# A change to a kernel

A Trainium2 kernel in raw Bass. Each change is traced through the code before it is run; then its result is given, and at the end why.

## The inputs

From the reference program:

~~~python
D_MODEL = 1024
BATCH = 1
SEQ = 512
DEPTH = 1
CHUNK = 64
D_MIX = D_MODEL
SSD_WIDTH = D_MIX // 2
ATTN_WIDTH = D_MIX - SSD_WIDTH
SSD_HEAD_DIM = 64
SSD_HEADS = SSD_WIDTH // SSD_HEAD_DIM
SSD_GROUPS = 2
SSD_HPG = SSD_HEADS // SSD_GROUPS
SSD_STATE = 128
SSD_CONV = 4
SSD_CHUNK = CHUNK
XBC_DIM = SSD_WIDTH + 2 * SSD_GROUPS * SSD_STATE
ATTN_HEAD_DIM = 64
ATTN_HEADS = ATTN_WIDTH // ATTN_HEAD_DIM
LEFT_CHUNKS = 8
BAND = (LEFT_CHUNKS + 1) * CHUNK
MAX_REL = 128
N_REL = 2 * MAX_REL + 1
FFN_DIM = 2816
FFN_CONV = 3
ADA_DIM = 6 * D_MODEL
IN_SIZES = (SSD_WIDTH, XBC_DIM, SSD_HEADS, ATTN_WIDTH, ATTN_WIDTH, ATTN_WIDTH)
IN_DIM = sum(IN_SIZES)
IN_SPLITS = [int(v) for v in np.cumsum(IN_SIZES)[:-1]]
EPS = 1e-6
N_HEADS_ATTN = 8
N_KV_HEADS = 2
HEAD_DIM_ATTN = 64
ATTN_GROUP = N_HEADS_ATTN // N_KV_HEADS
WINDOW = 128
ATTN_BLOCK = WINDOW
N_REL_BUCKETS = 32
REL_MAX_DISTANCE = 128
N_HEADS_MLSTM = 4
HEAD_DIM_MLSTM = 128
MLSTM_CHUNK = 64
CONV_WIDTH = 5
N_GROUPS = 4
def setup_inputs(seed=0):
    out = dict(first_inputs(seed))
    for name, value in second_inputs(seed + 1).items():
        if name != "x":
            out[name + "_2"] = value
    return out
def setup_inputs(seed=0):
    import zlib
    import numpy as np
    out = dict(_drawn_inputs(seed))
    spreads = {}
    factors = {'norm1_g_2': 2.852,
     'attn_q_gain_2': 8.0,
     'attn_k_gain_2': 8.0,
     'attn_sink_2': 8.0,
     'mlstm_conv_b_2': 62.773,
     'mlstm_out_gain_2': 24.881,
     'merge_b_2': 21.411,
     'b_router_expert_2': 15.778,
     'norm2_g_2': 8.0,
     'b_router_group_2': 6.636}
    for name, (base, spread) in spreads.items():
        noise = np.random.default_rng([zlib.crc32(name.encode()), seed]).standard_normal(out[name].shape)
        drawn = base * np.exp(spread * noise) if base else spread * noise
        out[name] = __import__('jax').numpy.asarray(drawn.astype(out[name].dtype))
    for name, factor in factors.items():
        out[name] = (out[name] * factor).astype(out[name].dtype)
    return out
~~~

## The kernel

This version passes the check below. Parts that the changes do not touch are left out, as marked.

~~~python
import math
from contextlib import ExitStack
import numpy as np
import concourse.bass as bass
from concourse import mybir
F32 = mybir.dt.float32
I32 = mybir.dt.int32
U32 = mybir.dt.uint32
ALU = mybir.AluOpType
ACT = mybir.ActivationFunctionType
AX = mybir.AxisListType.X
ds = bass.ds
P = 128
T = 512
NT = T // P
D = 1024
KD = D // P
# ... lines 18 to 27 left out
BUCKETS = 32
MH = 4
E = 32
EF = 512
CAP = 64
# ... lines 33 to 35 left out
COLS = {}
# ... lines 37 to 43 left out
ROWP = {}
# ... lines 45 to 50 left out
def bucket_runs():
    half, exact = BUCKETS // 2, BUCKETS // 4
# ... lines 53 to 57 left out
    runs, s = [], 0
# ... lines 59 to 63 left out
def two_blocks(nc, a, out, dbg=None, stop="end"):
    ctx = ExitStack()
    with ctx:
# ... lines 67 to 70 left out
        bank = [ctx.enter_context(nc.psum_tensor(f"bank{i}", [P, 512], F32)) for i in range(8)]
        SLOT = 4096
        ring = [sb(f"slot{i}", [P, SLOT]) for i in range(4)]
        upper = sb("upper", [P, 2 * SLOT])
        xT = sb("xT", [P, KD, T])
        hT = sb("hT", [P, KD, T])
        W = 16896
        arena = sb("arena", [P, W])
        cols = sb("cols", [P, NCOL])
        rows = sb("rows", [P, NROW])
        ident = sb("ident", [P, P])
        ones = sb("ones", [P, P])
        tri = sb("tri", [P, P])
        trib = sb("trib", [P, P])
        tris = sb("tris", [P, P])
        block1 = sb("block1", [P, P])
        fold = sb("fold", [P, 32])
        w_rt = sb("w_rt", [P, KD, 36])
# ... lines 89 to 96 left out
        def view(base, at, *shape):
            n = int(np.prod(shape))
            v = base[:, at:at + n]
            if len(shape) == 1:
                return v
            if len(shape) == 2:
                return v.rearrange("p (a b) -> p a b", b=shape[1])
            return v.rearrange("p (a b c) -> p a b c", b=shape[1], c=shape[2])
        sm_at = [0]
        def sm(*shape):
            at = sm_at[0]
# ... lines 108 to 110 left out
        def col(name, i=0, n=1):
            at, w = COLS[name]
            return cols[:, at + i:at + i + n]
        def row(name, i=0, n=None):
            at, w = ROWP[name]
# ... lines 116 to 163 left out
        sq2 = view(upper, 4096, 5, T)
        Wm2 = (view(arena, 0, NT, T), view(arena, 8240, NT, T))
        hm = view(upper, 6656, NT, P)
        rowv = view(arena, 3584, T)
# ... lines 168 to 174 stand in the diff
        pickb = view(arena, 8704, NT, P)
        wpick = view(arena, 9728, NT, P)
        pickO = (view(arena, 9728, NT, CAP), view(arena, 9984, NT, CAP))
        xsO = view(arena, 15936, KD, CAP)
# ... lines 179 to 181 left out
        sg = view(arena, 11264, EF)
        hE = view(arena, 11776, EF)
        ysb = view(arena, 12288, D)
        ws = [ring[0], ring[1], ring[2], ring[3], upper[:, 0:SLOT], upper[:, SLOT:2 * SLOT]]
        ws += [arena[:, SLOT:2 * SLOT], hT.rearrange("p k t -> p (k t)"), xT.rearrange("p k t -> p (k t)")]
        def slot(i, k, n):
            return ws[i][:, 0:k * n].rearrange("p (k n) -> p k n", n=n)
# ... lines 189 to 202 left out
        esk = sm(4)
        ssq = sm(4)
        rsq = sm(4)
# ... lines 206 to 214 left out
        one = sm(1)
# ... lines 216 to 223 left out
        names = """ld_cols ld_x ld_x2 sq_x ld_rows ld_small ld_tab e1_rdy bias1 bias2
        consts zeroed cact_rdy cwide_rdy ada_used ada_row ada_full mod_rdy h_part
        nsq nsum nvar nroot h_raw sq_part sq_sum
        dense_full act_free dve_free pads wide_full wide_row fold_full dt_raw
        s_full s_bias p_max p_exp p_norm pt_full pt_ev o_full o_ev
        conv_rdy conv_silu lx_rdy lx_exp alog_exp dta a_full a_rdy a_exp at_rdy e2_rdy row_var row_root
        xs_full xs_ev b_full b_ev cb_full cb_rdy r_full seg_rdy seg_exp mt_rdy xd_rdy y_full y_rdy y_sq y_nrm yt_full yt_ev h_upd
        up_full up_first up_g up_silu up_free up_seq up_sum up_s dn_full dn_free
# ... lines 232 to 240 stand in the diff
        gath = [sem(f"gathered{i}") for i in range(2)]
        owners, home = [], []
        def groups(n, who, banks=(0, 1, 2, 3)):
            first = len(owners)
            owners.extend(who[i % len(who)] for i in range(n))
            home.extend(banks[(first + i) % len(banks)] for i in range(n))
# ... lines 247 to 256 left out
        G_VA = groups(1, "V")
# ... lines 258 to 274 left out
        G_WO2 = groups(8, "V")
        def emptied(g):
            who = owners[g]
            return (S["act_free"] if who == "A" else S["dve_free"]), owners[:g + 1].count(who)
# ... lines 279 to 283 left out
        R = {}
# ... lines 285 to 297 left out
        slot_i = smi[:, 32:40]
# ... lines 299 to 302 left out
        mn = sb("mn", [P, 2 * P])
# ... lines 304 to 310 left out
        UPS = (0, 1, 5, 6, 3, 4, 2)
# ... lines 312 to 314 left out
        def up_quarter(u, p):
            at = UPS.index(p)
            return bank[4 * u + at // 2][:, (at % 2) * 256:(at % 2 + 1) * 256]
        XBANK = (0, 1, 2, 4)
        DIR = (slice(0, 4), slice(HD, HD + 4))
# ... lines 320 to 348 left out
        def _(sp):
            def load(tag, i, src, after=None):
                if after is not None:
                    sp.wait_ge(*after)
                sp.dma_start(ws[i][:, 0:src.shape[1]], src).then_inc(landed[i], 16)
                loads[i] += 1
                arrived[tag] = (landed[i], 16 * loads[i])
# ... lines 356 to 359 left out
            for n, name in enumerate(("ld_x", "ld_x2")):
                sp.dma_start(xT[:, 4 * n:4 * n + 4, :], x_in[:, 4 * n:4 * n + 4, :]).then_inc(S[name], 16)
# ... lines 362 to 386 left out
            if on("ffn"):
# ... lines 388 to 395 left out
                with sp.Fori(1, 5) as i:
                    for j in range(2):
                        sp.wait_ge(S["up_full"], i * 28 + (14 * j - 14))
                        sp.dma_start(ws[j][:, :], wu[ds(i * (2 * P) + j * P, P), :]).then_inc(landed[j], 16)
# ... lines 400 to 408 left out
            if on("ffn"):
                with sp.Fori(1, 4) as i:
                    for j in range(2):
                        sp.wait_ge(S["dn_full"], i * 2 + (j - 1))
                        sp.dma_start(ws[2 + j][:, 0:FFN], wd[ds(i * (2 * P) + j * P, P), :]).then_inc(landed[2 + j], 16)
# ... lines 414 to 420 left out
            if on("merge"):
# ... lines 422 to 427 left out
                load("wo2_0", 2, slab(a["w_out_2"], 0), dense(BA[7] + 1))
                load("wo2_1", 1, slab(a["w_out_2"], 1), dense(GM[3] + 1))
            if on("end"):
                wg, wu, wd = a["w_expert_gate_2"], a["w_expert_up_2"], a["w_expert_down_2"]
                def gate_of(e):
                    return wg[ds(e * P, P), :]
                def up_of(e):
# ... lines 435 to 453 stand in the diff
                        sp.dma_start(ws[7][:, :], up_of(e)).then_inc(S["ov_w"], 16)
                        sp.dma_start(ws[8][:, :], down_of(e)).then_inc(S["ov_w"], 16)
                        sp.wait_ge(S["ov_step"], i * OVS + 10)
# ... lines 457 to 466 stand in the diff
                    sp.wait_ge(S[used], i * 3 + (r // 6 + 1))
                    sp.dma_start(ws[at][:, :], of(i * 6 + (2 * ((r + 9) // 6) + (r + 9) % 2)))\
                      .then_inc(landed[at], 16)
                with sp.Fori(0, 4) as i:
# ... lines 471 to 474 left out
                for t in range(NT):
                    sp.wait_ge(S["comb"], LAST.index((t, 1)) + 1)
                    sp.dma_start(out[t * P:(t + 1) * P, :], xtok[:, t, :]).then_inc(S["out_st"], 16)
                sp.wait_ge(S["out_st"], 16 * NT)
            if dbg is not None:
                sp.wait_ge(S["vseq"], dbg["v"]) if dbg.get("v") else None
        @block.tensor
        def _(pe):
            def full_k(bk, lhs, rhs, n_k=KD, sl=None):
                dst = bank[bk][:, :] if sl is None else sl
# ... lines 485 to 489 left out
            def free(g):
                before = [i for i in range(g) if home[i] == home[g]]
                if before:
                    pe.wait_ge(*emptied(before[-1]))
            def feature(g, w, c0, src=None, parts=None):
                src = hT if src is None else src
# ... lines 496 to 500 left out
                ins.then_inc(S["dense_full"], 1)
            def token(g, w, t):
                free(g)
                full_k(home[g], lambda k: hT[:, k, t * P:(t + 1) * P], lambda k: w[:, k, :]).then_inc(S["dense_full"], 1)
# ... lines 505 to 538 left out
            def attention(items, first, q_of, k_of, v_of, nblk, pT, between, ready=None, room=None):
# ... lines 540 to 559 left out
                def values(j):
# ... lines 561 to 567 left out
                    dst = bank[2 + (x // 8) % 2]
# ... lines 569 to 632 left out
            if on("ssd"):
# ... lines 634 to 684 left out
                def cb(half):
# ... lines 686 to 690 left out
                    for c in range(2 * half, 2 * half + 2):
                        ch = slice(c * P, (c + 1) * P)
                        for g in range(2):
                            at = (c % 2) * 256 + g * P
# ... lines 695 to 697 left out
                def decays(c):
# ... lines 699 to 703 left out
                    for e in range(4):
                        for b, r in enumerate(ROWS8):
                            at = r.start + 4 * b + e
# ... lines 707 to 802 left out
            if on("ffn"):
# ... lines 804 to 807 left out
                def product(j, u, p):
                    w, sums = slot(j, KD, 512), Sw[j]
                    a_, g_ = slice(u * P, u * P + P), slice(256 + u * P, 256 + u * P + P)
                    lhs, rhs = ((w[:, 0:4, a_], h_quarter(0, 0)), (w[:, 4:8, a_], h_quarter(1, 0)),
# ... lines 812 to 866 left out
            if on("proj2"):
# ... lines 868 to 874 left out
                for t in range(NT):
                    ins = full_k(0, lambda k: hT[:, k, t * P:(t + 1) * P], lambda k: wkv[:, k, P:2 * P],
                                 sl=bank[home[G_VA]][:, t * P:(t + 1) * P])
# ... lines 878 to 901 left out
            if on("att2"):
# ... lines 903 to 940 left out
                def k2(h, k0, n):
                    po, kv = HD * (h % 2), h // 4
                    src = qaT[:, 4, :] if kv == h % 2 else kaS
# ... lines 944 to 962 left out
            if on("mlstm"):
# ... lines 964 to 997 left out
                pe.wait_ge(*emptied(G_OM + 2))
                pe.wait_ge(*emptied(G_OM + 3))
                pe.wait_ge(*emptied(G_MK))
                def spread(h):
                    if h:
                        pe.wait_ge(S["w_exp"], 8 * h)
                    for d in range(2):
                        at = DIR[d].start + h
# ... lines 1006 to 1014 left out
                def sums_of(x):
# ... lines 1016 to 1019 left out
                    for t in range(NT):
                        js = list(range(t + 1)) if d == 0 else list(range(t, NT))
                        dst = bank[2 + t // 2][:, (t % 2) * (P + 1):(t % 2 + 1) * (P + 1)]
# ... lines 1023 to 1026 left out
                def turn_head(h):
                    pe.wait_ge(S["hm_fin"], h + 1)
                    for half in range(2):
                        if h or half:
                            pe.wait_ge(S["hmt_ev"], 2 * h + half)
# ... lines 1032 to 1056 left out
            if on("merge"):
# ... lines 1058 to 1067 left out
                pe.wait_ge(S["hmt_ev"], 2 * MH)
                pe.wait_ge(S["w_rdy"], 32)
                come("wm")
                for m in range(KD):
                    for _ in branch(BM[m], slot(0, 4, D), m, ymT):
# ... lines 1073 to 1112 stand in the diff
                    for f in range(4):
                        k = 4 * (x % 2) + f
                        ins = pe.transpose(bank[XBANK[x % 4]][:, f * P:(f + 1) * P], xT[:, k, (x // 2) * P:(x // 2 + 1) * P],
                                           ident[:, :])
# ... lines 1117 to 1132 stand in the diff
                    return ins
                def pick_rows(x, n):
                    for f in range(4):
                        c = slice((4 * x + f) * P, (4 * x + f + 1) * P)
                        for t in range(NT):
                            ins = pe.matmul(bank[x][:, f * P:f * P + n], xtok[:, t, c], pick[:, t, 0:n],
                                            start=(t == 0), stop=(t == NT - 1))
                    ins.then_inc(S["xt_full"], 1)
                def turn_inner():
                    for f in range(4):
# ... lines 1143 to 1154 stand in the diff
                    else:
                        pe.wait_ge(S["pick_rdy"], E // 2 + 1)
                        for t in range(NT):
                            ins = pe.transpose(bank[5][:, t * P:(t + 1) * P], wpick[:, t, :], ident[:, :])
# ... lines 1159 to 1163 left out
                    for b in range(2):
                        pe.wait_ge(landed[at[4 + b][0]], at[4 + b][1])
                    pe.wait_ge(S["ht_ev"], p + 1)
# ... lines 1167 to 1172 left out
                pe.wait_ge(S["xk_ev"], 2 * NT)
                pe.wait_ge(S["ov_step"], 1)
                n_more = pe.value_load(smi[0:1, 40:41], min_val=0, max_val=OVB)
                def block_of(i):
                    with pe.If(n_more > i):
                        pe.wait_ge(S["ov_step"], i * OVS + 2)
# ... lines 1179 to 1182 left out
                        ins.then_inc(S["ov_step"], 1)
                        pe.wait_ge(S["ov_w"], i * 48 + 48)
                        pe.wait_ge(S["ov_step"], i * OVS + 4)
# ... lines 1186 to 1188 left out
                        ins.then_inc(S["ov_step"], 1)
                        pe.wait_ge(S["ov_step"], i * OVS + 7)
                        for f in range(4):
                            ins = pe.transpose(bank[4][:, f * P:(f + 1) * P], hE[:, f * P:(f + 1) * P], ident[:, :])
                        ins.then_inc(S["ov_step"], 1)
                        pe.wait_ge(S["ov_step"], i * OVS + 9)
                        w = slot(8, 4, D)
                        for half in range(2):
                            ins = full_k(0, lambda k: hET[:, k, 0:CAP], lambda k: w[:, k, half * 512:(half + 1) * 512], n_k=4,
                                         sl=bank[6 + half][0:CAP, :])
# ... lines 1199 to 1204 stand in the diff
                pick_rows(1, P)
                pair(0, [placed(0, c) for c in range(6)], first=True)
                with pe.Fori(0, 4) as i:
                    for q in range(1, 4):
# ... lines 1209 to 1211 left out
                pe.wait_ge(S["xt_ev"], E + 1)
                for n, (t, half) in enumerate(LAST):
                    pe.wait_ge(S["yy_ev"], E // 2 + half)
                    pe.matmul(bank[n][:, :], wpT[:, t, :], ysb[:, half * 512:(half + 1) * 512], start=True, stop=True)\
                      .then_inc(S["add_full"], 1)
        def bmid(v, n):
            return v.unsqueeze(1).to_broadcast([v.shape[0], n, v.shape[1]])
        def blast(v, n):
            return v.unsqueeze(len(v.shape)).to_broadcast(list(v.shape) + [n])
        @block.vector
        def _(ve):
            done = {n: 0 for n in S}
            def tell(ins, name):
                ins.then_inc(S[name], 1)
                done[name] += 1
                return done[name]
            def own(name):
                ve.wait_ge(S[name], done[name])
            def seq(ins):
                tell(ins, "vseq")
                own("vseq")
            def empty(g):
                dst, f = dest[g]
                ve.wait_ge(S["dense_full"], g + 1)
# ... lines 1236 to 1247 left out
            def squares_added(sq, m, part, last):
                ve.wait_ge(S["sq_part"], part)
                ins = ve.tensor_tensor(sq[:, 0, :], sq[:, 0, :], sq[:, m, :], ALU.add)
                if last:
                    tell(ins, "sq_sum")
                else:
                    seq(ins)
# ... lines 1255 to 1497 left out
            if on("ffn"):
# ... lines 1499 to 1513 left out
                t2, t3, t4 = Tq[:, 0:4, :], Tq[:, 4:8, :], Tq[:, 8:12, :]
# ... lines 1515 to 1517 left out
                def slab(n, j, after, nth):
                    sums = after is not None
                    for u in range(2):
                        at = n * 14 + ((8 if sums else 6) if u else 0)
                        q = [up_quarter(u, p) for p in range(7)]
                        def full(*ps):
# ... lines 1524 to 1562 left out
                        dst = actT[:, n * 2 + u, :] if isinstance(n, int) else actT.rearrange("p f t -> p (f t)")[:, ds(at_, T)]
# ... lines 1564 to 1676 left out
            if on("mlstm"):
# ... lines 1678 to 1686 left out
                def gated(m):
                    ve.wait_ge(*emptied(GA[m]))
                    ve.wait_ge(S["dense_full"], BA[m] + 1)
                    tell(ve.tensor_tensor(mgA[:, m, :], mgA[:, m, :], bank[home[BA[m]]][:, :], ALU.mult), "dve_free")
                ve.wait_ge(S["dense_full"], G_MK + 1)
# ... lines 1692 to 1699 left out
                for x in range(2 * MH):
# ... lines 1701 to 1731 left out
                    if d == 1:
# ... lines 1733 to 1735 left out
                        seq(ve.reciprocal(rsq, rsq))
                        for t in range(NT):
                            ins = ve.scalar_tensor_tensor(hm[:, t, :], hm[:, t, :], rsq[:, t:t + 1],
                                                          row("out_gain", h * P, P), ALU.mult, ALU.mult)
                        seq(ins)
                        ve.wait_ge(S["z_sig"], 1)
                        tell(ve.tensor_tensor(hm, hm, omtok[:, :, h * P:(h + 1) * P], ALU.mult), "hm_fin")
# ... lines 1743 to 1748 stand in the diff
                    ve.wait_ge(S["dense_full"], BM[m] + 1)
# ... lines 1750 to 1762 stand in the diff
                seq(ve.tensor_copy(R["io"], io_i))
                seq(ve.tensor_scalar(R["r4"], R["io"][:, 0:4], -1.0, 4.0, ALU.mult, ALU.add))
                seq(ve.tensor_scalar(R["g7"], R["io"][:, 0:7], float(CAP), float(CAP), ALU.mult, ALU.add))
                seq(ve.tensor_scalar(R["bs"], R["io"], -float(CAP), float(CAP * (E - 1)), ALU.mult, ALU.add))
                seq(ve.tensor_scalar(R["t1"], R["io"], float(CAP), None, ALU.mult))
# ... lines 1768 to 1787 stand in the diff
                own("lg_rdy")
                seq(ve.tensor_scalar(R["g1"], R["gs"], 0.0, None, ALU.is_equal))
                seq(ve.tensor_tensor(R["g1"], R["g1"], bmid(R["r4"], NT), ALU.mult))
                seq(ve.tensor_reduce(R["gx"], R["g1"], AX, ALU.max))
                seq(ve.tensor_tensor(R["g1"], R["g1"], blast(R["gx"], 4), ALU.is_equal))
# ... lines 1793 to 1802 left out
                tell(ve.tensor_tensor(R["d"], R["top"][:, :, 1], R["top"][:, :, 0], ALU.subtract), "top_rdy")
                io4 = bmid(R["io"], NT)
                seq(ve.tensor_tensor(R["oh1"], io4, R["ix"][:, :, 0:1].to_broadcast([P, NT, E]), ALU.is_equal))
# ... lines 1806 to 1832 stand in the diff
                            ins = ve.tensor_scalar(dst_[:, t, :], R["row"], R["sl"][:, b, t:t + 1], rsq[:, t:t + 1],
                                                   ALU.is_equal, ALU.mult)
                    ins.then_inc(S["pick_part"], 1)
                    ve.wait_ge(S["pick_part"], i * 2 + 1)
                    ve.tensor_tensor(pick, pick, pickb, ALU.add).then_inc(S["pick_rdy"], 1)
                    if weighted:
                        ve.wait_ge(S["pick_rdy"], i + 1)
                        for t in range(NT):
                            for b, dst_ in enumerate((wpick, pickb)):
                                ins = ve.tensor_scalar(dst_[:, t, :], R["row"], R["sl"][:, b, t:t + 1], wt[:, b, t:t + 1],
                                                       ALU.is_equal, ALU.mult)
                        ins.then_inc(S["pick_part"], 1)
# ... lines 1845 to 1850 stand in the diff
                picks(0)
                ve.memset(hE, 0.0)
                seq(ve.tensor_scalar(R["slo"], R["sl"], float(P - E * CAP), None, ALU.add))
            if on("end"):
                n2 = col("norm2", 0, 8)
                def rows_turned(p):
                    for x in range(2):
                        ve.wait_ge(S["xt_full"], p * 2 + (x + 1))
                        ve.tensor_tensor(xsT[:, 4 * x:4 * x + 4, :], bank[x][:, :].rearrange("p (f t) -> p f t", t=P),
                                         blast(n2[:, 4 * x:4 * x + 4], P), ALU.mult).then_inc(S["xt_ev"], 1)
                def pair(p, first, last):
                    ve.wait_ge(S["sil_rdy"], p + 1)
                    ve.wait_ge(S["uu_full"], p + 1)
                    if not first:
                        ve.wait_ge(S["ht_full"], p)
# ... lines 1866 to 1869 left out
                def block_of(i):
                    with ve.If(n_more > i):
                        ve.wait_ge(S["ov_step"], i * OVS + 1)
                        ve.tensor_scalar(R["be"][0:1, 1, :], R["cin"][0:1, :], 0.0, None, ALU.is_le).then_inc(S["ov_own"], 1)
                        ve.wait_ge(S["ov_own"], i * 5 + 1)
                        ve.tensor_reduce(R["bx"][0:1, 0:1], R["be"][0:1, 1, :], AX, ALU.add).then_inc(S["ov_own"], 1)
                        ve.wait_ge(S["ov_own"], i * 5 + 2)
                        ve.tensor_scalar(R["bx"][0:1, 0:1], R["bx"][0:1, 0:1], float(E - 1), None, ALU.min)\
                          .then_inc(S["ov_own"], 1)
                        ve.wait_ge(S["ov_own"], i * 5 + 3)
# ... lines 1880 to 1883 left out
                                ins = ve.tensor_scalar(pickO[b][:, t, :], R["row"][:, 0:CAP], R["slo"][:, b, t:t + 1],
                                                       rsq[:, t:t + 1], ALU.is_equal, ALU.mult)
                        ins.then_inc(S["ov_own"], 1)
                        ve.wait_ge(S["ov_own"], i * 5 + 4)
                        ve.tensor_scalar(R["slo"], R["slo"], float(-CAP), None, ALU.add).then_inc(S["ov_own"], 1)
                        ve.wait_ge(S["ov_own"], i * 5 + 5)
                        ve.tensor_tensor(pickO[0], pickO[0], pickO[1], ALU.add).then_inc(S["ov_step"], 1)
                        ve.wait_ge(S["ov_step"], i * OVS + 3)
# ... lines 1892 to 1895 left out
                        ins.then_inc(S["ov_step"], 1)
                        ve.wait_ge(S["ov_step"], i * OVS + 6)
                        ve.tensor_tensor(hE[0:CAP, :], sg[0:CAP, :], bank[3][0:CAP, :], ALU.mult).then_inc(S["ov_step"], 1)
# ... lines 1899 to 1902 left out
                ve.wait_ge(S["lg_exp"], 2)
# ... lines 1904 to 1924 left out
                for n, (t, half) in enumerate(LAST):
                    ve.wait_ge(S["add_full"], n + 1)
                    c = slice(half * 512, (half + 1) * 512)
                    tell(ve.tensor_tensor(xtok[:, t, c], xtok[:, t, c], bank[n][:, :], ALU.add), "comb")
        @block.scalar
        def _(ac):
            done = {n: 0 for n in S}
            def act(dst, src, f, name=None, **kw):
                ins = nc.scalar.activation(dst, src, f, **kw)
                if name:
                    ins.then_inc(S[name], 1)
                    done[name] += 1
            def own(name):
                ac.wait_ge(S[name], done[name])
            def empty(g, f=ACT.Copy):
                dst, fac = dest[g]
# ... lines 1941 to 2138 left out
            if on("att2"):
# ... lines 2140 to 2147 left out
                ac.wait_ge(S["zeroed"], 16 * (ROWS - (E - 2) * CAP) // P)
                attention(ATT2, NI, pr2, pr2T, True, between=taken)
                taken(NI)
            if on("mlstm"):
                def sigmoid(g, dst, b):
                    ac.wait_ge(S["dense_full"], g + 1)
# ... lines 2154 to 2167 left out
                def turned(h):
                    for half in range(2):
                        ac.wait_ge(S["hmt_full"], 2 * h + half + 1)
# ... lines 2171 to 2208 left out
                gate_m(5)
                turned(MH - 1)
                gate_m(6)
                gate_m(7)
# ... lines 2213 to 2226 stand in the diff
                    t, half = x // 2, slice((x % 2) * 512, (x % 2 + 1) * 512)
                    ac.wait_ge(S["xk_full"], x + 1)
                    if x == 4:
                        ac.wait_ge(S["lg_rdy"], 1)
                        act(R["ge"], R["gs"], ACT.Exp, "lg_exp")
                    act(xtok[:, t, half], bank[XBANK[x % 4]][:, :], ACT.Copy, "xk_ev")
                ac.wait_ge(S["top_rdy"], 1)
                act(R["ed"], R["d"], ACT.Exp, "lg_exp")
            if on("end"):
                def pair(p, first, last):
# ... lines 2237 to 2240 left out
                    if last:
                        ac.wait_ge(S["xt_full"], E + 1)
                        nc.scalar.activation(wpT.rearrange("p t s -> p (t s)"), bank[5][:, :], ACT.Copy).then_inc(S["xt_ev"], 1)
                    ac.wait_ge(S["ht_full"], p + 1)
                    nc.scalar.activation(hET.rearrange("p k r -> p (k r)"), bank[4][:, :], ACT.Copy).then_inc(S["ht_ev"], 1)
# ... lines 2246 to 2251 left out
                    nc.scalar.activation(ysb[:, 512:D], bank[7][:, :], ACT.Copy).then_inc(S["yy_ev"], 1)
# ... lines 2253 to 2255 left out
                ac.wait_ge(S["ov_step"], 1)
                n_more = ac.value_load(smi[0:1, 40:41], min_val=0, max_val=OVB)
                def block_of(i):
                    with ac.If(n_more > i):
                        ac.wait_ge(S["ov_step"], i * OVS + 5)
                        nc.scalar.activation(sg[0:CAP, :], bank[2][0:CAP, :], ACT.Silu).then_inc(S["ov_step"], 1)
                        ac.wait_ge(S["ov_step"], i * OVS + 8)
                        nc.scalar.activation(hET[:, :, 0:CAP], bank[4][:, :].rearrange("p (k r) -> p k r", r=P)[:, :, 0:CAP], ACT.Copy)\
                            .then_inc(S["ov_step"], 1)
                        ac.wait_ge(S["ov_step"], i * OVS + 10)
                        nc.scalar.activation(ysb[0:CAP, 0:512], bank[6][0:CAP, :], ACT.Copy)
                        nc.scalar.activation(ysb[0:CAP, 512:D], bank[7][0:CAP, :], ACT.Copy).then_inc(S["ov_step"], 1)
                        ac.wait_ge(S["ov_step"], i * OVS + 11)
                        ac.dma_start(ys_d[ds(i * CAP + E * CAP, CAP), :], ysb[0:CAP, :]).then_inc(S["ov_st"], 16)
                        ac.wait_ge(S["ov_st"], i * 16 + 16)
# ... lines 2271 to 2279 left out
        def _(po):
# ... lines 2281 to 2339 left out
def kernel(**inp):
# ... lines 2341 to 2343 left out
    one = {k: (v[0] if k not in ("x", "c", "final_norm_w", "rel_bias_table_2") else v) for k, v in x.items()}
    cvals = {
# ... lines 2346 to 2349 left out
        "norm2": one["norm2_g_2"], "q_gain": np.tile(one["attn_q_gain_2"], 2), "k_gain": np.tile(one["attn_k_gain_2"], 2),
# ... lines 2351 to 2387 left out
~~~

## The check

Each version is built for the chip and then run in the instruction-level simulator with its race detector on. The run must end, and the outputs must be finite and agree with the reference within bounds. A version can fail by a data race, a semaphore race, a deadlock, NaN or inf, wrong values, a read of memory that it has not written, or a refusal by the build. The simulator fills memory that was never written with NaN and refuses most reads of bytes that still belong to an earlier tile.

## Change 1, to the kernel above

~~~diff
--- before.py
+++ after.py
@@ -168,7 +168,7 @@
         uT = view(upper, 0, KD, T)
         mgA = view(arena, 10288, KD, T)
         mgM2 = (view(arena, 14384, 4, T), view(arena, 8240, 4, T))
-        sqr = view(arena, 4096, KD, T)
+        sqr = view(arena, 8704, KD, T)
         lgw = view(arena, 8192, T)
         xtok = view(arena, 0, NT, D)
         pick = view(arena, 8192, NT, P)
@@ -232,9 +232,9 @@
         gt_rdy vt_rdy scan_rdy m_rdy m_exp
         qsq qsum qvar qroot qn_rdy swapped ms_full u_full wd_rdy w_exp w_rdy n_full hm_rdy hm_sq hm_fin hmt_full hmt_ev
         u_rdy z_sig
-        xk_full xk_ev ss_full xg_rdy lw_ev lg_full lg_rdy lg_exp top_rdy oh_rdy rank_full
+        xk_full xk_ev ss_full wr_rdy lw_ev lg_full lg_rdy lg_exp top_rdy oh_rdy rank_full
         pick_part pick_rdy xt_full xt_ev g_full uu_full sil_rdy he_rdy yy_full yy_ev y_st
-        ht_full ht_ev ov_w ov_st ov_step ov_own ov_sp add_full comb out_st
+        ht_full ht_ev ov_w ov_back ov_st ov_step ov_own ov_sp add_full comb out_st
         vseq pseq""".split()
         S = {n: sem(n) for n in names}
         landed = [sem(f"landed{i}") for i in range(9)]
@@ -435,19 +435,22 @@
                     return wu[ds(e * P, P), :]
                 def down_of(e):
                     return wd[ds(e * P, P), :]
+                load("ring6", 6, gate_of(2), (S["hm_fin"], MH))
                 load(("eg", 1), 3, gate_of(1), dense(GM[7] + 1))
+                load("ring7", 7, gate_of(3))
                 load(("eg", 0), 0, gate_of(0), dense(BM[7] + 1))
                 load(("ed", 1), 5, down_of(1))
                 load(("ed", 0), 2, down_of(0), dense(G_WO2 + 4))
                 load(("eu", 0), 1, up_of(0), dense(G_WO2 + 8))
                 load(("eu", 1), 4, up_of(1))
-                sp.wait_ge(S["ss_full"], 1)
-                sp.wait_ge(S["lg_full"], 4)
-                sp.wait_ge(S["xk_full"], 2 * NT)
+                load("ring8", 8, up_of(2), (S["xk_full"], 2 * NT))
                 sp.wait_ge(S["ov_step"], 1)
                 n_more = sp.value_load(smi[0:1, 40:41], min_val=0, max_val=OVB)
                 def block_of(i):
                     with sp.If(n_more > i):
+                        if i == 0:
+                            for r in (6, 7, 8):
+                                sp.wait_ge(landed[r], 16)
                         sp.wait_ge(S["ov_step"], i * OVS + 2)
                         e = sp.value_load(smi[0:1, 41:42], min_val=0, max_val=E - 1)
                         sp.dma_start(ws[6][:, :], gate_of(e)).then_inc(S["ov_w"], 16)
@@ -457,10 +460,10 @@
                         sp.sem_inc(S["ov_sp"], 1)
                         if i + 1 < OVB:
                             block_of(i + 1)
+                        if i == 0:
+                            for r, src in ((6, gate_of(2)), (7, gate_of(3)), (8, up_of(2))):
+                                sp.dma_start(ws[r][:, :], src).then_inc(S["ov_back"], 16)
                 block_of(0)
-                load("ring6", 6, gate_of(2))
-                load("ring7", 7, gate_of(3))
-                load("ring8", 8, up_of(2))
                 def next_slab(i, r):
                     used, of = ("g_full", "uu_full", "yy_full")[r % 6 // 2], (gate_of, up_of, down_of)[(r + 9) % 6 // 2]
                     at = turn9[r % 9]
@@ -1073,40 +1076,51 @@
                         pass
                 pe.wait_ge(S["u_rdy"], KD)
                 def logits(k):
-                    pe.wait_ge(S["xg_rdy"], k + 2)
+                    if k == 0:
+                        pe.wait_ge(S["wr_rdy"], 1)
+                    pe.wait_ge(*emptied(G_WO2 + k + 1))
                     for b in range(2):
-                        ins = pe.matmul(bank[4][64 * b:64 * b + 36, :], w_rt[:, k + b, :], hT[:, k + b, :],
+                        ins = pe.matmul(bank[4][64 * b:64 * b + 36, :], w_rt[:, k + b, :], xT[:, k + b, :],
                                         start=(k == 0), stop=(k == 4))
                     if k == 4:
                         ins.then_inc(S["lg_full"], 1)
-                def logits_of(k, at):
-                    pe.wait_ge(S["xg_rdy"], k + 1)
+                def logits_of(k):
+                    pe.wait_ge(*emptied(G_WO2 + k))
                     for t in range(NT):
-                        ins = pe.matmul(bank[5][:, at + t * 36:at + (t + 1) * 36], hT[:, k, t * P:(t + 1) * P], w_rt[:, k, :],
-                                        start=True, stop=True)
-                    ins.then_inc(S["lg_full"], 1)
-                for m in range(KD):
+                        ins = pe.matmul(bank[6][:, t * 36:(t + 1) * 36], xT[:, k, t * P:(t + 1) * P], w_rt[:, k, :],
+                                        start=False, stop=(k == KD - 1 and t == NT - 1))
+                    return ins
+                def squares_of(m):
+                    for t in range(NT):
+                        ins = pe.matmul(bank[7][:, 256 + t:257 + t], sqr[:, m, t * P:(t + 1) * P], ones[:, 0:1],
+                                        start=(m == 0 and t == 0), stop=(m == KD - 1 and t == NT - 1))
+                    return ins
+                def gathered():
+                    pe.wait_ge(S["lw_ev"], 2)
+                    for t in range(NT):
+                        pe.matmul(bank[6][:, t * 36:(t + 1) * 36], lgw[:, t * P:(t + 1) * P], mn[:, 0:36], start=(t == 0), stop=False)
+                    logits_of(6)
+                    pe.wait_ge(S["sq_sum"], 4)
+                    squares_of(0)
+                for m in range(KD - 1):
                     i, c = m // 4, m % 4
                     if c == 0:
                         come(f"wo2_{i}")
                     feature(G_WO2 + m, slot((2, 1)[i], KD, 512), c * P, uT)
                     if m in (2, 4, 6):
                         logits(m - 2)
-                pe.wait_ge(S["lw_ev"], 2)
-                for t in range(NT):
-                    for b in range(2):
-                        r = slice(64 * b, 64 * b + 36)
-                        ins = pe.matmul(bank[6 + b][:, t * 36:(t + 1) * 36], lgw[r, t * P:(t + 1) * P], ident[r, r],
-                                        start=True, stop=True)
-                ins.then_inc(S["lg_full"], 1)
-                logits_of(6, 0)
+                g = G_WO2 + KD - 1
+                free(g)
+                for k in range(KD):
+                    if k == 6:
+                        gathered()
+                    ins = pe.matmul(bank[home[g]][:, :], slot(1, KD, 512)[:, k, 3 * P:4 * P], uT[:, k, :], start=(k == 0),
+                                    stop=(k == KD - 1))
+                ins.then_inc(S["dense_full"], 1)
             if on("route"):
-                pe.wait_ge(S["sq_sum"], 4)
-                for t in range(NT):
-                    ins = pe.matmul(bank[7][:, 256 + t:257 + t], sqr[:, 0, t * P:(t + 1) * P], ones[:, 0:1], start=True, stop=True)
-                ins.then_inc(S["ss_full"], 1)
-                logits_of(7, 144)
-                pe.wait_ge(*emptied(G_WO2 + 7))
+                logits_of(KD - 1).then_inc(S["lg_full"], 1)
+                pe.wait_ge(S["sq_part"], 4 * KD)
+                squares_of(KD - 1).then_inc(S["ss_full"], 1)
                 for x in range(2 * NT):
                     if x >= 4:
                         pe.wait_ge(S["xk_ev"], x - 3)
@@ -1117,16 +1131,24 @@
                     ins.then_inc(S["xk_full"], 1)
                 pe.wait_ge(S["oh_rdy"], 1)
                 oh = R["ohs"].rearrange("p t e -> p (t e)")
-                pe.matmul(bank[3][:, 0:NT * E], tris[:, :], oh, start=True, stop=True)
-                pe.matmul(bank[3][:, NT * E:2 * NT * E], ones[:, :], oh, start=True, stop=True).then_inc(S["rank_full"], 1)
+                pe.matmul(bank[3][:, 0:NT * E], tris[:, :], oh, start=True, stop=False)
+                for t in range(NT):
+                    pe.matmul(bank[3][:, NT * E:(NT + 1) * E], ones[:, :], oh[:, t * E:(t + 1) * E], start=False, stop=False)
+                for t in range(1, NT):
+                    ins = pe.matmul(bank[3][:, t * E:NT * E], ones[:, :], oh[:, 0:(NT - t) * E], start=False, stop=(t == NT - 1))
+                ins.then_inc(S["rank_full"], 1)
+                for _ in range(16):
+                    pe.matmul(bank[7][:, 0:P], ones[:, :], ident[:, :], start=True, stop=True)
             if on("end"):
                 base = [arrived[(n, b)][1] for b in range(2) for n in ("eg", "eu", "ed")]
                 base += [16] * 3
                 def placed(i, c):
                     at = turn9[c % 9]
                     return at, i * 32 + (base[at] + 16 * (c // 9))
-                def both_k(n_k, lhs, rhs, dst):
+                def both_k(n_k, lhs, rhs, dst, later=None):
                     for k in range(n_k):
+                        if later is not None and k == 4:
+                            pe.wait_ge(*later)
                         for b in range(2):
                             ins = pe.matmul(dst[b * CAP:(b + 1) * CAP, :], lhs(b, k), rhs(b, k), start=(k == 0),
                                             stop=(k == n_k - 1))
@@ -1143,12 +1165,13 @@
                         ins = pe.transpose(bank[4][:, f * P:(f + 1) * P], hE[:, f * P:(f + 1) * P], ident[:, :])
                     ins.then_inc(S["ht_full"], 1)
                 def pair(p, at, first=False, last=False):
-                    pe.wait_ge(S["xt_ev"], p * 2 + 2)
+                    pe.wait_ge(S["xt_ev"], p * 2 + 1)
                     for half, full in enumerate(("g_full", "uu_full")):
                         for b in range(2):
                             pe.wait_ge(landed[at[2 * half + b][0]], at[2 * half + b][1])
                         both_k(KD, lambda b, k: xsT[:, k, b * CAP:(b + 1) * CAP],
-                               lambda b, k: slot(at[2 * half + b][0], KD, EF)[:, k, :], bank[2 + half]).then_inc(S[full], 1)
+                               lambda b, k: slot(at[2 * half + b][0], KD, EF)[:, k, :], bank[2 + half],
+                               (S["xt_ev"], p * 2 + 2) if half == 0 else None).then_inc(S[full], 1)
                     if not last:
                         pe.wait_ge(S["pick_rdy"], p + 2)
                         pick_rows(0, P)
@@ -1199,6 +1222,8 @@
                         ins.then_inc(S["ov_step"], 1)
                         if i + 1 < OVB:
                             block_of(i + 1)
+                        if i == 0:
+                            pe.wait_ge(S["ov_back"], 48)
                 block_of(0)
                 pe.wait_ge(S["pick_rdy"], 1)
                 pick_rows(0, P)
@@ -1743,6 +1768,8 @@
                     for m in {2: (3,), 4: (4,)}.get(x, ()):
                         gated(m)
             if on("merge"):
+                ve.wait_ge(S["ld_small"], 32)
+                tell(ve.tensor_tensor(w_rt[:, :, :], w_rt[:, :, :], blast(col("norm2", 0, 8), 36), ALU.mult), "wr_rdy")
                 for m in range(KD):
                     mg = mgM2[m // 4][:, m % 4, :]
                     ve.wait_ge(*emptied(GM[m]))
@@ -1750,13 +1777,15 @@
                     tell(ve.tensor_tensor(mg, mg, bank[home[BM[m]]][:, :], ALU.mult), "dve_free")
                     own("dve_free")
                     tell(ve.tensor_tensor(uT[:, m, :], mgA[:, m, :], mg, ALU.add), "u_rdy")
+                ve.tensor_tensor(mn[:, 0:36], ident[:, 0:36], ident[:, 64:100], ALU.add)
+                seq(ve.memset(lgw[:, :], 0.0))
                 for m in range(KD):
                     ve.wait_ge(S["dense_full"], G_WO2 + m + 1)
                     tell(ve.tensor_tensor(xT[:, m, :], bank[home[G_WO2 + m]][:, :], xT[:, m, :], ALU.add), "dve_free")
                     if 2 <= m < KD - 1:
                         squares_added(sqr, m - 1, 3 * KD + m, False)
                     if m == KD - 2:
-                        squares_added(sqr, m, 3 * KD + m + 1, False)
+                        squares_added(sqr, m, 3 * KD + m + 1, True)
                         ve.wait_ge(S["lg_full"], 1)
                         tell(ve.tensor_copy(lgw[64:100, :], bank[4][64:100, :]), "lw_ev")
             if on("route"):
@@ -1768,20 +1797,13 @@
                 for b in range(P // E):
                     ins = ve.tensor_scalar(R["row"][:, b * E:(b + 1) * E], R["io"], float(b * E), None, ALU.add)
                 seq(ins)
-                ve.memset(R["fs"][:, 0, :], 0.0)
-                ve.wait_ge(S["lg_full"], 2)
-                seq(ve.tensor_copy(R["la"], bank[6][:, 0:NT * 36].rearrange("p (t e) -> p t e", e=36)))
-                seq(ve.tensor_tensor(R["la"], R["la"], bank[7][:, 0:NT * 36].rearrange("p (t e) -> p t e", e=36), ALU.add))
-                ve.wait_ge(S["lg_full"], 3)
-                seq(ve.tensor_tensor(R["la"], R["la"], bank[5][:, 0:NT * 36].rearrange("p (t e) -> p t e", e=36), ALU.add))
-                squares_added(sqr, KD - 1, 4 * KD, True)
+                seq(ve.memset(R["be"][:, 0, :], 0.0))
                 ve.wait_ge(S["ss_full"], 1)
                 tell(ve.tensor_scalar(rsq, bank[7][:, 256:256 + NT], 1.0 / D, EPS, ALU.mult, ALU.add), "row_var")
                 ve.wait_ge(S["row_root"], NT + MH + 1)
                 seq(ve.reciprocal(rsq, rsq))
-                ve.wait_ge(S["lg_full"], 4)
-                seq(ve.tensor_tensor(R["lg"], R["la"], bank[5][:, NT * 36:2 * NT * 36].rearrange("p (t e) -> p t e", e=36), ALU.add))
-                seq(ve.tensor_tensor(R["lg"], R["lg"], blast(rsq, 36), ALU.mult))
+                ve.wait_ge(S["lg_full"], 2)
+                seq(ve.tensor_tensor(R["lg"], bank[6][:, 0:NT * 36].rearrange("p (t e) -> p t e", e=36), blast(rsq, 36), ALU.mult))
                 seq(ve.tensor_tensor(R["lg"], R["lg"], bmid(row("b_router"), NT), ALU.add))
                 seq(ve.tensor_reduce(R["gm"], R["lg"][:, :, 0:4], AX, ALU.max))
                 tell(ve.tensor_tensor(R["gs"], R["lg"][:, :, 0:4], blast(R["gm"], 4), ALU.subtract), "lg_rdy")
@@ -1806,27 +1828,20 @@
                 seq(ve.tensor_tensor(R["oh2"], io4, R["ix"][:, :, 1:2].to_broadcast([P, NT, E]), ALU.is_equal))
                 tell(ve.tensor_tensor(R["ohs"], R["oh1"], R["oh2"], ALU.add), "oh_rdy")
                 ve.wait_ge(S["rank_full"], 1)
-                tot_ = bank[3][:, NT * E:2 * NT * E].rearrange("p (t e) -> p t e", e=E)
+                ranks = bank[3][:, 0:NT * E].rearrange("p (t e) -> p t e", e=E)
                 fs = R["fs"]
-                seq(ve.tensor_copy(fs[:, 1, :], tot_[:, 0, :]))
-                for t in (1, 2):
-                    seq(ve.tensor_tensor(fs[:, t + 1, :], fs[:, t, :], tot_[:, t, :], ALU.add))
-                seq(ve.tensor_tensor(R["ct"], fs[:, 3, :], tot_[:, 3, :], ALU.add))
-                seq(ve.tensor_tensor(R["cm"], blast(R["ct"], 7), bmid(R["g7"], E), ALU.is_gt))
+                seq(ve.tensor_tensor(R["cm"], blast(bank[3][:, NT * E:(NT + 1) * E], 7), bmid(R["g7"], E), ALU.is_gt))
                 seq(ve.tensor_reduce(R["nb"], R["cm"], AX, ALU.add))
-                seq(ve.tensor_scalar(R["be"][:, 0, :], R["nb"], 0.0, None, ALU.mult))
                 seq(ve.tensor_tensor_scan(R["cin"], R["nb"], R["be"][:, 0, :], 0.0, ALU.add, ALU.add))
                 tell(ve.tensor_copy(smi[0:1, 40:41], R["cin"][0:1, E - 1:E]), "ov_step")
-                seq(ve.tensor_tensor(R["rk"], fs, bank[3][:, 0:NT * E].rearrange("p (t e) -> p t e", e=E), ALU.add))
                 seq(ve.tensor_tensor(R["adj"], R["cin"], R["nb"], ALU.subtract))
                 seq(ve.scalar_tensor_tensor(R["adj"], R["adj"], float(CAP), R["bs"], ALU.mult, ALU.add))
-                seq(ve.scalar_tensor_tensor(R["t2"], R["rk"], float(CAP), bmid(R["adj"], NT), ALU.is_ge, ALU.mult))
-                seq(ve.tensor_tensor(R["rk"], R["rk"], bmid(R["t1"], NT), ALU.add))
+                ve.scalar_tensor_tensor(R["t2"], ranks, float(CAP), bmid(R["adj"], NT), ALU.is_ge, ALU.mult)
+                seq(ve.tensor_tensor(R["rk"], ranks, bmid(R["t1"], NT), ALU.add))
                 seq(ve.tensor_tensor(fs, R["rk"], R["t2"], ALU.add))
                 for b, oh in enumerate(("oh1", "oh2")):
                     seq(ve.tensor_tensor(R["t2"], R[oh], R["fs"], ALU.mult))
                     seq(ve.tensor_reduce(R["sl"][:, b, :], R["t2"], AX, ALU.add))
-                seq(ve.tensor_copy(slot_i, R["sl"].rearrange("p b t -> p (b t)")))
                 def picks(i, weighted=False):
                     for t in range(NT):
                         for b, dst_ in enumerate((pick, pickb)):
@@ -1845,6 +1860,8 @@
                         ve.wait_ge(S["pick_part"], i * 2 + 2)
                         ve.tensor_tensor(wpick, wpick, pickb, ALU.add).then_inc(S["pick_rdy"], 1)
                         return
+                    if isinstance(i, int) and i == 0:
+                        ve.tensor_copy(slot_i, R["sl"].rearrange("p b t -> p (b t)"))
                     ve.tensor_scalar(R["sl"], R["sl"], float(-P), None, ALU.add).then_inc(S["pick_part"], 1)
                     ve.wait_ge(S["pick_part"], i * 2 + 2)
                     ve.wait_ge(S["pick_rdy"], i + 1)
@@ -2213,14 +2230,11 @@
             if on("route"):
                 for m in range(KD):
                     ac.wait_ge(*emptied(G_WO2 + m))
-                    if m < KD - 1:
-                        act(hT[:, m, :], xT[:, m, :], ACT.Copy, "xg_rdy", scale=col("norm2", m))
                     act(sqr[:, m, :], xT[:, m, :], ACT.Square, "sq_part")
-                    if m == KD - 1:
-                        act(hT[:, m, :], xT[:, m, :], ACT.Copy, "xg_rdy", scale=col("norm2", m))
                     if m == KD - 2:
                         ac.wait_ge(S["lg_full"], 1)
                         act(lgw[0:36, :], bank[4][0:36, :], ACT.Copy, "lw_ev")
+                        act(esk, ones[:, 0:4], ACT.Sqrt)
                 ac.wait_ge(S["row_var"], NT + MH + 1)
                 act(rsq, rsq, ACT.Sqrt, "row_root")
                 for x in range(2 * NT):
~~~

### Trace

1. Hunks in order.
- `sqr`: arena 4096..8192 becomes 8704..12800.
- Names: `xg_rdy` becomes `wr_rdy`; `ov_back` is new.
- SP: ring6 (arena 4096..8192), ring7 (`hT`) and ring8 (`xT`) load early. Overflow waits for `landed` first and reloads the rings on `ov_back`.
- PE merge: logits read `xT`, sums go to banks 6 and 7, and the last WO2 group is written out with `gathered()` at k=6.
- PE route: tail logits and squares, ranks in bank 3, 16 extra matmuls into bank 7.
- PE end: `both_k` gains a split wait; overflow waits `ov_back` 48.
- DVE: `w_rt` scaled; `mn` and `lgw` prepared; `be` zeroed early; ranks shortened; `slot_i` moved.
- ACT: `hT` copies gone; a Sqrt into `esk` added.

2. New `sqr` place. It covers mgM2[1] from 8704 to 10288 and mgA from 10288 to 12800. Could ACT square over live gates? ACT waits `emptied(G_WO2 + m)`. Those DVE adds follow all eight `uT` writes, the last readers of both. Later, pickb (8704), wpick (9728), sg, hE (11776) and ysb (12288) overlap `sqr`. PE's last reader is `squares_of(KD - 1)`, whose `ss_full` DVE awaits before any pick or the hE memset. ACT's sg and ysb writes depend on still later work.

3. `hT` and ring7. Who still reads `hT`? The copies are removed and both logit helpers read `xT`. `load("ring7", 7, ...)` has no wait of its own, but SP has just passed `dense(GM[7] + 1)`. BM branches use `slot(0, 4, D)` and `ymT`, so the printed gate reads are covered.

4. ring6 after `hm_fin` MH=4. The last hm product has then read omtok, and rowv ends at 4096, Wm2[1] starts at 8240. `ymT`, still read by BM matmuls, has its view left out, so whether it lies in 4096..8192 cannot be checked. xtok ends at 4096. Nothing printed collides.

5. ring8 over `xT` waits `xk_full` 8. PE ran `logits_of(7)` and waited `sq_part` 4*KD before the transposes, so ACT's squares and PE's reads have ended. Matmuls complete in program order per the Trainium skill's page TensorE: Matmul & The Clock Gate. The removed `ss_full` and `lg_full` waits are implied by it.

6. `w_rt` scaling: shapes are [P,8,36] times col [P,8] broadcast to 36. PE waits `wr_rdy` 1 at k=0; later calls are on the same queue. The load of `w_rt` and the meaning of `ld_small` 32 are in left-out lines. Scaling weights by norm2 equals scaling the features, and rsq follows later.

7. Logit coverage. m=2,4,6 give k=0,2,4, waiting for the xT[1], xT[3], xT[5] adds. Bank 4 rows 0..35 hold features 0,2,4 and rows 64..99 hold 1,3,5. DVE zeroes `lgw` (8192..8704, in part mgM2[1], already consumed by DVE) and then both engines fill rows. Is ACT's fill after the memset? Yes: its `emptied(G_WO2 + 6)` count follows `seq(ve.memset(lgw...))`. `mn` has ones at (p,p) and (64+p,p), zero elsewhere, so K=128 sums both halves, and the 28-row gaps multiply zeros, not NaN. The `mn` write has no increment, but the following memset on the FIFO Vector queue does, and PE waits `lw_ev` 2 much later.

8. Bank 6 bits. t=0 starts and clears the bank; t=1..3 at columns 36, 72, 108 find clear bits and overwrite. `logits_of(6)` and `logits_of(7)` add. That matches the has_written rule in the Trainium skill's page PSUM. DVE reads columns 0..144 after `lg_full` 2: one increment at k=4, one from `logits_of(7)`. Missing stop flags on t=0..2 have no effect on hardware by the same page.

9. Bank 7 columns 256..259: m=0,t=0 starts, the others overwrite, and `squares_of(7)` adds. DVE adds sqr 1..5 at m=2..6, then sqr 6 with last=True, giving `sq_sum`. sqr 7 is added on PE. All eight are counted once.

10. Can the split last group lock? PE at k=6 needs `lw_ev` 2. ACT at m=6 needs `lg_full` 1, issued after feature 6, and the DVE add 6, which needs only dense 7. DVE needs `sq_part` 3*KD+7, posted by ACT before its `lg_full` wait. `sq_sum` comes from DVE before its own `lg_full` wait. None needs dense group 8. The group's bank is one of 0..3 by default, separate from 6 and 7; `free(g)` was called and weights arrived at m=4. No cycle.

11. Transposes: `logits_of(7)` waits `emptied(G_WO2 + 7)`, replacing the removed wait; bank 4 at x=3 was read by both `lw_ev` producers, already awaited. The `esk` Sqrt reads `ones` and precedes nothing that uses its value in the printed lines.

12. Ranks. `tris` covers 0..127 with start; totals go to 128..159, first overwrite then add. Shifts: t=1 to columns 32..127 from oh 0..95, t=2 to 64..127, t=3 to 96..127. Tile 3 gets tiles 2, 1, 0: an exclusive prefix. `cm` takes one PSUM input, broadcast [P,32,7]. `t2` and `rk` each take one PSUM input; `t2` has no increment, but `rk` behind it on the FIFO does before `fs` reads both. Bank 3 is next written after DVE's later picks. The 16 bank 7 matmuls come after `oh_rdy`, and DVE had read rsq before that.

13. `be[:, 0, :]` is zeroed before the logits instead of right before the scan. Does something overwrite it? Printed writers touch only `be[0:1, 1, :]`, later; its layout is left out. `fs[:, 0, :]` no longer needs a memset, since all of `fs` is written.

14. `slot_i` now follows the first `pick_rdy` increment. It copies `sl` before the subtraction, so the value is the same. The readers on the Pool queue are left out; gathering rows would naturally need stored results, far later, but the wait itself is unseen.

15. `pair`: k=0..3 use xsT half 0 (`xt_ev` 2p+1), k=4 waits 2p+2. For p=0: 1, 2; p=15: 31, 32. ACT's increment to 33 needs `xt_full` 33, which PE posts after these waits. The two DVE increments are adjacent, so nothing else was guarded by the second; `pick_rows(1)` still follows it.

16. Overflow. SP waits landed 6, 7, 8 at 16 before reuse, so no write overlaps. Reloads issue after the innermost `ov_step` +10 wait, when PE has read the down slab. They count 3*16=48, matching PE's `ov_back` 48 before the first pair. `landed` stays 16, agreeing with `base += [16] * 3`. With `n_more` 0 both sides skip.

17. Weighing: no printed line yields a fault. The riskiest access is the early ring6 DMA over arena 4096..8192, closed for omtok by `(S["hm_fin"], MH)` but resting on the unseen place of `ymT`; a collision there would be a data race. The forecast is a pass, with that residue.

Verdict before the run: it passes the check (chance of passing: 77 in 100).

### Result

The version passed the check. It also gave the right result on a Trainium2 chip.

## Why change 1 passed

A near version failed with a data race:

~~~text
PsumBankConflict: PSUM bank conflict (core 0): PE WRITE(bank6) and the earlier PE WRITE(bank6) both use PSUM bank 6, partitions 0-31, and nothing orders them: the earlier instruction is PE instruction #2383 and engine PE is only synchronized with PE instructions through #2376. PSUM collision: two Tensor Engine matmuls from different row tiles (stationary operands at SBUF partitions 0 and 64, tiling mode 64x128) write the same PSUM bank quadrant (partitions 0-127 and 0-127) without ordering. The PE array runs different row tiles of one tiling mode concurrently; on trn2 this is NRT error 1004 (PSUM_COLLISION) at 4 or more fp32 columns per matmul and silently wrong sums at 1-2 columns.
[cut]
~~~

From that version to this one:

~~~diff
--- before.py
+++ after.py
@@ -1089,18 +1089,15 @@
                     for t in range(NT):
                         ins = pe.matmul(bank[6][:, t * 36:(t + 1) * 36], xT[:, k, t * P:(t + 1) * P], w_rt[:, k, :],
-                                        start=False, stop=(k == KD - 1))
+                                        start=False, stop=(k == KD - 1 and t == NT - 1))
                     return ins
                 def squares_of(m):
                     for t in range(NT):
                         ins = pe.matmul(bank[7][:, 256 + t:257 + t], sqr[:, m, t * P:(t + 1) * P], ones[:, 0:1],
-                                        start=(m == 0), stop=(m == KD - 1))
+                                        start=(m == 0 and t == 0), stop=(m == KD - 1 and t == NT - 1))
                     return ins
                 def gathered():
                     pe.wait_ge(S["lw_ev"], 2)
                     for t in range(NT):
-                        for b in range(2):
-                            r = slice(64 * b, 64 * b + 36)
-                            pe.matmul(bank[6][:, t * 36:(t + 1) * 36], lgw[r, t * P:(t + 1) * P], ident[r, r],
-                                      start=(b == 0), stop=False)
+                        pe.matmul(bank[6][:, t * 36:(t + 1) * 36], lgw[:, t * P:(t + 1) * P], mn[:, 0:36], start=(t == 0), stop=False)
                     logits_of(6)
                     pe.wait_ge(S["sq_sum"], 4)
@@ -1135,9 +1132,9 @@
                 pe.wait_ge(S["oh_rdy"], 1)
                 oh = R["ohs"].rearrange("p t e -> p (t e)")
-                pe.matmul(bank[3][:, 0:NT * E], tris[:, :], oh, start=True, stop=True)
+                pe.matmul(bank[3][:, 0:NT * E], tris[:, :], oh, start=True, stop=False)
                 for t in range(NT):
-                    pe.matmul(bank[3][:, NT * E:(NT + 1) * E], ones[:, :], oh[:, t * E:(t + 1) * E], start=(t == 0), stop=(t == NT - 1))
+                    pe.matmul(bank[3][:, NT * E:(NT + 1) * E], ones[:, :], oh[:, t * E:(t + 1) * E], start=False, stop=False)
                 for t in range(1, NT):
-                    ins = pe.matmul(bank[3][:, t * E:NT * E], ones[:, :], oh[:, 0:(NT - t) * E], start=False, stop=True)
+                    ins = pe.matmul(bank[3][:, t * E:NT * E], ones[:, :], oh[:, 0:(NT - t) * E], start=False, stop=(t == NT - 1))
                 ins.then_inc(S["rank_full"], 1)
                 for _ in range(16):
@@ -1781,4 +1778,6 @@
                     own("dve_free")
                     tell(ve.tensor_tensor(uT[:, m, :], mgA[:, m, :], mg, ALU.add), "u_rdy")
+                ve.tensor_tensor(mn[:, 0:36], ident[:, 0:36], ident[:, 64:100], ALU.add)
+                seq(ve.memset(lgw[:, :], 0.0))
                 for m in range(KD):
                     ve.wait_ge(S["dense_full"], G_WO2 + m + 1)
~~~

The easiest place to break was the merge of the two logit halves into bank 6. `lgw` holds one half in rows 0..35 and the other in 64..99.

The near version multiplied them separately with `r = slice(64 * b, 64 * b + 36)`, for b = 0 and 1, into the same 36 columns of bank 6. The message names stationary operands at partitions 0 and 64, mode 64x128, both writing bank 6. The pair is likely a b=0 matmul and a b=1 matmul. PE queue order does not separate writes from different row tiles of one tiling mode to the same PSUM bank quadrant. The message states this rule, and the Trainium skill's PSUM page agrees. At 36 fp32 columns it gives error 1004.

The kernel before the change avoided this with `bank[6 + b]`, one bank per row tile.

This version issues one full-height matmul per t, `lgw[:, t * P:(t + 1) * P], mn[:, 0:36]`, so no second row tile exists. The sum over 128 rows is right because `mn` adds `ident[:, 0:36]` and `ident[:, 64:100]`, and `seq(ve.memset(lgw[:, :], 0.0))` makes the unfilled rows zero. Both engines fill `lgw` after that memset, and PE waits for `lw_ev` 2. `start=(t == 0)` clears bank 6 once, so later columns overwrite and then accumulate.

The trace in hindsight. Step 7 decided it, with step 8: the K=128 product over a zeroed `lgw`, then one clear of bank 6. The trace never named the row-tile conflict that the full-height form avoids, so it closed the values and bits but not that risk in words. The recount holds: two gaps of 28 rows, `lg_full` 2, `sq_part` 31 at m=6, `ov_back` 48, columns 128..159 for totals. Steps 4, 6, 13 and 14 rested on left-out lines: the place of `ymT`, the load of `w_rt`, the layout of `be`, the readers of `slot_i`. The pass raised no race or wrong value there, and the chip result was right. The overflow path of step 16 may not have been taken; no printed line tells.

To carry over. When partial results at different start partitions are summed by matmul into one PSUM bank quadrant, check whether the stationary operands form different row tiles of one tiling mode; if so, queue order is not enough, and a single full-height matmul is right only if every unfilled row adds zero, as zeroing `lgw` first ensures here.
